# A change to a kernel

A Trainium2 kernel in Tile. Each change is traced through the code before it is run; then its result is given, and at the end why.

## The inputs

From the reference program:

~~~python
D_MODEL = 1024
BATCH = 1
SEQ = 1024
DEPTH = 1
HEAD_DIM = 64
ATTN_WIDTH = D_MODEL // 2
N_ATTN_HEADS = ATTN_WIDTH // HEAD_DIM
N_KV_HEADS = 2
GQA_GROUP = N_ATTN_HEADS // N_KV_HEADS
KV_WIDTH = N_KV_HEADS * HEAD_DIM
N_BRANCH = 3
MLP_WIDTH = D_MODEL - ATTN_WIDTH
MLP_GROUP_DIM = 64
N_MLP_GROUPS = MLP_WIDTH // MLP_GROUP_DIM
MIX_WIDTH = ATTN_WIDTH + MLP_WIDTH
IN_SIZES = (ATTN_WIDTH, KV_WIDTH, KV_WIDTH, KV_WIDTH, KV_WIDTH, KV_WIDTH, KV_WIDTH,
            N_BRANCH * N_ATTN_HEADS, MLP_WIDTH, MLP_WIDTH)
IN_WIDTH = sum(IN_SIZES)
CMP_LEN = 32
CMP_STRIDE = 16
CMP_HIDDEN = 256
SLC_LEN = 64
SLC_TOPK = 16
WINDOW = 512
QBLK = 64
CHUNK = 128
D_FF = -(-8 * D_MODEL // (3 * 256)) * 256
ALPHA = (2.0 * DEPTH) ** 0.25
BETA = (8.0 * DEPTH) ** -0.25
LN_EPS = 1e-5
NEG = -1e30
FORCED_SCORE = 1e6
kernel_name = "hymba_nsa_gmlp_deepnorm_adaln"
_first_inputs = setup_inputs
_narrow_inputs = setup_inputs
~~~

The reference program's inputs, by name, type and shape:

~~~text
x: float32 [1, 1024, 1024]
c: float32 [1, 1024]
w_ada: float32 [1, 1024, 6144]
b_ada: float32 [1, 6144]
w_in: float32 [1, 1024, 2328]
cmp_pos: float32 [1, 2, 32, 64]
cmp_w1: float32 [1, 2, 2048, 256]
cmp_w2: float32 [1, 2, 256, 64]
vn_g: float32 [1, 512]
vn_b: float32 [1, 512]
w_s: float32 [1, 8, 128, 128]
b_s: float32 [1, 8, 128]
out_g: float32 [1, 1024]
w_o: float32 [1, 1024, 1024]
ln1_g: float32 [1, 1024]
ln1_b: float32 [1, 1024]
w1: float32 [1, 1024, 2816]
w3: float32 [1, 1024, 2816]
w2: float32 [1, 2816, 1024]
ln2_g: float32 [1, 1024]
ln2_b: float32 [1, 1024]
~~~

## The kernel

This version passes the check below. Parts that the changes do not touch are left out, as marked.

~~~python
from contextlib import ExitStack
import concourse.bass as bass
import concourse.tile as tile
from concourse import mybir
from concourse.masks import make_identity
from concourse._compat import with_exitstack
F32 = mybir.dt.float32
F32R = mybir.dt.float32r
AF = mybir.ActivationFunctionType
ALU = mybir.AluOpType
AX = mybir.AxisListType.X
PSUM = bass.MemoryType.PSUM
MULT, ADD, SUB = ALU.mult, ALU.add, ALU.subtract
S = 1024
D = 1024
NT = 8
NK = 8
NH = 8
ALPHA = 2.0 ** 0.25
EPS = 1e-5
BIG = 4.0e32
SLOPE = [2.0 ** -(h + 1) for h in range(NH)]
OFF = {"q": 0, "kc": 512, "vc": 640, "ksl": 768, "vsl": 896, "kwn": 1024, "vwn": 1152, "gt": 1280, "u": 1304, "v": 1816}
NOSYNC = mybir.DependencyInfo(mybir.DependencyClass.NoSync, mybir.DependencyReason.DATA)
NB, NR = 41, 4
PMAX, LEAD, TL = 10, 50.0, 2
WO = {(1, 0): 4}
NPT = 6
GR = ((0, 1), (1, 1), (2, 1), (3, 1), (4, 2), (6, 1), (7, 1))
EO, ES = 2, 1
RL = (2, 1, 0)
PU, NVS = (1, (2, 4, 6, 7)), (1, 1, 2, 2, 2, 2, 2, 2)
UA, PK = 6, 3
def f(ap):
    return ap.bitcast(F32)
@with_exitstack
def hymba_kernel(ctx, tc, x, c, w_ada, b_ada, w_in, cmp_pos, cmp_w1, cmp_w2, vn_g, vn_b, w_s, b_s,
# ... lines 38 to 41 left out
    V_, P_, A_ = nc.vector, nc.gpsimd, nc.scalar
    dma = nc.sync.dma_start
    cst = ctx.enter_context(tc.tile_pool(name="cst", bufs=1))
    blk = ctx.enter_context(tc.tile_pool(name="blk", bufs=1))
    sml = ctx.enter_context(tc.tile_pool(name="sml", bufs=2))
    pss = ctx.enter_context(tc.tile_pool(name="pss", bufs=2, space=PSUM))
    psg = ctx.enter_context(tc.tile_pool(name="psg", bufs=4, space=PSUM))
    dram = ctx.enter_context(tc.tile_pool(name="dram", bufs=1, space=bass.MemoryType.DRAM))
    cnt, lasth, lastp, lasts = [0], [], [], []
    marks = []
    def nm_(p):
        cnt[0] += 1
        return f"{p}{cnt[0]}"
    def B(nm="b", dt=F32):
        return blk.tile([128, 1024], dt, tag="b", name=nm_(nm), bufs=NB)
    def RAW(nm="raw"):
        return blk.tile([128, 1024], F32, tag="raw", name=nm_(nm), bufs=NR)
    def H2(dt=F32, tag="h2"):
        return sml.tile([128, 512], dt, tag=tag, name=nm_(tag), bufs=NPT if tag == "pt" else 4)
    def G(nm="g"):
        return psg.tile([128, 512], F32, tag="g", name=nm_(nm), bufs=3)
    def S2(nm="s"):
        return pss.tile([128, 2, 512], F32, tag="s", name=nm_(nm))
    def order(a, b):
        tc.add_manual_dep(a.ins, b.ins.name, NOSYNC, reason="order")
        return a
    def load(o, i, la=4):
        d = dma(o, i)
        if len(marks) >= la:
            order(d, marks[-la])
        return d
    def mm3(o, lh, rh, start, stop, after=None):
        a = nc.tensor.matmul(o, lh[0], rh[0], start=start, stop=False)
        if after is not None:
            order(a, after)
        nc.tensor.matmul(o, lh[0], rh[1], start=False, stop=False)
        r = nc.tensor.matmul(o, lh[1], rh[0], start=False, stop=stop)
        if stop:
            marks.append(r)
    def rnd(e, o, i):
        if e == "A":
            A_.activation(o, i, AF.Copy)
        else:
            V_.tensor_copy(o, i)
    def sub(o, i, h):
        return V_.tensor_tensor(o, i, f(h), SUB)
    def g64(ap):
        return ap.rearrange("p (g d) -> p g d", d=64)
    def bc64(ap, n):
        return ap.unsqueeze(2).to_broadcast([128, n, 64])
    ident = cst.tile([128, 128], F32, name="ident")
    make_identity(nc, ident)
    ones = cst.tile([128, 128], F32, name="ones")
    V_.memset(ones, 1.0)
    mhalf = cst.tile([128, 1], F32, name="mhalf")
    V_.memset(mhalf, -0.5)
    def rstd(o, v, n, scale):
        V_.tensor_scalar(o, v, scale, EPS, MULT, ADD)
        lastp[:] = [P_.tensor_tensor(o, o, mhalf.to_broadcast([128, n]), ALU.pow)]
    def trans4(p, src):
        for j in range(4):
            nc.tensor.transpose(out=p[:, j * 128:(j + 1) * 128], in_=src(j), identity=ident)
    seq = [None]
    def dseq(o, i):
        d = dma(o, i)
        if seq[0] is not None:
            order(d, seq[0])
        seq[0] = d
# ... lines 110 to 114 left out
    ccol = cst.tile([128, 8], F32, name="ccol")
    V_.tensor_copy(ccol, pc[:, 0:8])
    cact = cst.tile([128, 8], F32, name="cact")
    A_.activation(cact, ccol, AF.Tanh, scale=0.5)
# ... lines 119 to 121 left out
    def load_ada(q, n):
        for k4 in range(0, NK, 4 // n):
            t = B("ada")
            tv = t.rearrange("p (k a n) -> p k a n", k=4 // n, a=2)
            for a in range(2):
                dseq(tv[:, :, a, :], w_ada[k4 * 128:(k4 + 4 // n) * 128, a * 1024 + q * 128:a * 1024 + (q + n) * 128]
                     .rearrange("(k p) n -> p k n", p=128))
            for k in range(4 // n):
                adat[q, k4 + k] = t[:, k * 256 * n:(k + 1) * 256 * n]
    def load_x(hf, j):
        xb = B("x")
        dseq(xb.rearrange("p (t n) -> p t n", t=4),
             x[hf * 512:(hf + 1) * 512, j * 256:(j + 1) * 256].rearrange("(t p) n -> p t n", p=128))
        xt.append(xb)
    def split(raw, n=1024):
        h, l = B("wH", F32R)[:, :n], B("wL", F32R)[:, :n]
        rnd("A", h, raw)
        lasts[:] = [sub(l, raw, h)]
        return h, l
    wvr, wkr, wv, wkc, lastw = [], [], [], [], []
    def load_wv(k2):
        wvr.append(B("wvr"))
        dseq(wvr[k2].rearrange("p (k n) -> p k n", k=2),
             w_in[k2 * 256:(k2 + 1) * 256, OFF["v"]:OFF["v"] + 512].rearrange("(k p) n -> p k n", p=128))
    def load_wkc(k2):
        wkr.append(RAW("wkr")[:, 0:512])
        dseq(wkr[k2].rearrange("p (k n) -> p k n", k=2),
             w_in[k2 * 256:(k2 + 1) * 256, OFF["kc"]:OFF["kc"] + 256].rearrange("(k p) n -> p k n", p=128))
    def split_start(q):
        if q % 2 == 0:
            h, l = split(wvr[q // 2])
            for i in range(2):
                wv.append((h[:, i * 512:(i + 1) * 512], l[:, i * 512:(i + 1) * 512]))
            h, l = split(wkr[q // 2], 512)
            lastw.append(lasts[0])
            for i in range(2):
                wkc.append((h[:, i * 256:(i + 1) * 256], l[:, i * 256:(i + 1) * 256]))
# ... lines 159 to 172 left out
    cols = cst.tile([128, 80], F32, name="cols")
# ... lines 174 to 176 left out
    posT = cst.tile([128, 64], F32, name="posT")
    bcol, l1g, l1b, og, bs = cols[:, 0:48], cols[:, 48:56], cols[:, 56:64], cols[:, 64:72], cols[:, 72:80]
    mod = cst.tile([128, 4, 8], F32, name="mod")
    def ada_fma(acc, w, k, k0=0):
        if k == k0:
            return V_.tensor_scalar(acc, w, cact[:, k:k + 1], None, MULT)
        return V_.scalar_tensor_tensor(acc, w, cact[:, k:k + 1], acc, MULT, ADD)
    def ada_cols(acc, m, j0, c0, n):
        r = sml.tile([128, 2, n], F32, name="adr")
# ... lines 186 to 197 left out
    def affine_split(p, sc, sh, h, l, e="V"):
        t = H2()
        A_.activation(h, p, AF.Identity, scale=sc, bias=sh)
        if e == "V":
            A_.activation(t, p, AF.Identity, scale=sc, bias=sh)
        else:
            V_.tensor_scalar(t, p, sc, sh, MULT, ADD)
        if e == "P":
            lasth[:] = [P_.tensor_tensor(l, t, f(h), SUB)]
        else:
            lasth[:] = [sub(l, t, h)]
    hH = [B("hH", F32R) for _ in range(NK)]
    hL = [B("hL", F32R) for _ in range(NK)]
    def make_t(k, hf):
        p = G("pt")
        trans4(p, lambda j: xt[hf * 4 + k // 2][:, j * 256 + k % 2 * 128:j * 256 + (k % 2 + 1) * 128])
        return p
    def make_h(k, hf, p):
        cs = slice(hf * 512, hf * 512 + 512)
        affine_split(p, mod[:, 1, k:k + 1], mod[:, 0, k:k + 1], hH[k][:, cs], hL[k][:, cs], "P" if hf else "V")
    def OT(nm="ot"):
        return psg.tile([128, 512], F32, tag="ot", name=nm_(nm), bufs=1)
    def start_mm(k, hf):
        for t in range(4):
            sl = slice(hf * 512 + t * 128, hf * 512 + (t + 1) * 128)
            mm3(acc4[t // 2][:, t % 2, :], (hH[k][:, sl], hL[k][:, sl]), wv[k], k == 0, k == NK - 1)
        for a in range(2):
            wk = [w[:, a * 128:(a + 1) * 128] for w in wkc[k]]
            cs = slice(hf * 512, hf * 512 + 512)
            mm3(acck[a], wk, (hH[k][:, cs], hL[k][:, cs]), k == 0, k == NK - 1)
    def split_w_ws(src, views, small=False):
        raw = RAW()
        rv = raw.rearrange("p (k n) -> p k n", k=NK)
# ... lines 231 to 256 left out
    def proj_ts(t, w, o):
        sl = slice(t * 128, (t + 1) * 128)
        for k in range(NK):
            mm3(o, (hH[k][:, sl], hL[k][:, sl]), w[k], k == 0, k == NK - 1)
    def proj_ws(w, hf, o):
        cs = slice(hf * 512, hf * 512 + 512)
        for k in range(NK):
            mm3(o, w[k], (hH[k][:, cs], hL[k][:, cs]), k == 0, k == NK - 1)
# ... lines 265 to 298 left out
    def v_gelu(t, o):
        if t % 2 == 0:
            vn[t // 2] = B("vn")
        A_.activation(vn[t // 2][:, (t % 2) * 512:(t % 2) * 512 + 512], o, AF.Gelu_apprx_tanh)
    def norm_v(pairs):
        st = [sml.tile([128, 32], F32, name="st") for _ in pairs]
# ... lines 305 to 324 left out
    def advance(gen, after, n):
        for _ in range(n):
            try:
                gen.send(after)
            except StopIteration:
                return
# ... lines 331 to 354 left out
    def bgstep(n=1):
        for _ in range(n):
            for q in bgs:
                if q:
                    q.pop(0)()
    def lazy(nm):
        c_ = []
        def get():
            if not c_:
                c_.append(B(nm))
            return c_[0]
        return get
    def ada_tiles(src, acc, bias=None):
        def one(k):
            t = RAW("ada")
            for a in range(2):
                load(t[:, a * 512:(a + 1) * 512], src(k, a), 3)
            if k == 0 and bias is not None:
                P_.memset(acc(), 0.0)
                load(acc()[0:1], bias, 3)
                V_.scalar_tensor_tensor(acc(), t, cact[:, 0:1], acc(), MULT, ADD)
            else:
                ada_fma(acc(), t, k)
        for k in range(NK):
            bgs[0].append(lambda k=k: one(k))
        for _ in range(3):
            bgs[0].append(lambda: None)
    rowt = {}
    def ada_row(j, nm):
        acc = lazy("acc")
        ada_tiles(lambda k, a: w_ada[k * 128:(k + 1) * 128, j * 1024 + a * 512:j * 1024 + (a + 1) * 512], acc,
                  b_ada[0:1, j * 1024:(j + 1) * 1024])
        def fin():
            o = rowt[nm] = B(nm)
            for hf in range(2):
                p = G("pr")
                nc.tensor.matmul(p, ones, acc()[:, hf * 512:hf * 512 + 512], start=True, stop=True)
                V_.tensor_scalar(o[:, hf * 512:hf * 512 + 512], p, 1.0, None, ADD)
        bgs[0].append(fin)
    ada_row(2, "g1r")
    for hf in range(2):
        acc_ = lazy("acc")
        ada_tiles(lambda k, a, hf=hf: w_ada[k * 128:(k + 1) * 128, (3 + a) * 1024 + hf * 512:(3 + a) * 1024 + (hf + 1) * 512], acc_)
        bgs[0].append(lambda hf=hf, acc_=acc_: ada_cols(acc_().rearrange("p (a n) -> p a n", a=2), 2, 3, hf * 4, 4))
    A2 = cst.tile([128, 8], F32, name="A2")
    B2 = cst.tile([128, 8], F32, name="B2")
    def fin_ab():
        V_.tensor_tensor(A2, l1g, mod[:, 3, :], MULT)
        V_.tensor_tensor(B2, l1b, mod[:, 3, :], MULT)
        V_.tensor_tensor(B2, B2, mod[:, 2, :], ADD)
    bgs[0].append(fin_ab)
    kcH = cst.tile([128, 2, 64], F32R, name="kcH")
    kcL = cst.tile([128, 2, 64], F32R, name="kcL")
    vcm = [cst.tile([128, 128], F32R, name=f"vcm{i}") for i in range(2)]
    cmps = {}
    def cmp_blk(a, q):
        bb = RAW("blk")
        bv = bb.rearrange("p (l v n) -> p l v n", l=8, v=2)
        V_.memset(bv[:, :, :, 63:64], 0.0)
        for lp in range(2):
            for kv in range(2):
                base = kT[a][kv * 64:kv * 64 + 64, q * 16 + lp:q * 16 + lp + 1]
                iv = bass.AP(tensor=base.tensor, offset=base.offset, ap=[list(base.ap[0]), [2, 8], [16, 63]])
                pv = posT[kv * 64:kv * 64 + 64, a * 32 + q * 16 + lp:a * 32 + q * 16 + lp + 15:2].unsqueeze(2).to_broadcast([64, 8, 63])
                o = bv[lp * 64:lp * 64 + 64, :, kv, 0:63]
                order((V_ if kv or lp else P_).tensor_tensor(o, iv, pv, ADD), marks[-1])
        cmps[a, q] = split(bb)
    def cmp_mm(a, q, l4):
        if q == 0 and l4 == 0:
            cmps[a] = OT("hid")
        raw = RAW()
        r0 = (q * 8 + l4) * 128
        load(raw.rearrange("p (l n) -> p l n", l=4), cmp_w1[0, a, r0:r0 + 512].rearrange("(l p) n -> p l n", p=128))
        wh = split(raw)
        for l in range(4):
            mm3(cmps[a][:, 0:256], [t[:, (l4 + l) * 128:(l4 + l + 1) * 128] for t in cmps[a, q]],
                [t[:, l * 256:(l + 1) * 256] for t in wh], q == 0 and l4 + l == 0, q == 1 and l4 + l == 7)
    def cmp_fin(a):
        cb = B("cb")
        hs, hT = cb[:, 0:256], cb[:, 256:512].rearrange("p (a n) -> p a n", a=2)
        w2a = cb[:, 512:640].rearrange("p (a d) -> p a d", a=2)
        w2d = cb[:, 640:896].rearrange("p (a z d) -> p a z d", a=2, z=2)
        load(w2a, cmp_w2[0, a].rearrange("(i p) d -> p i d", p=128))
        A_.activation(hs, cmps[a][:, 0:256], AF.Gelu_apprx_tanh)
        yield
        p = G("ph")
        for i in range(2):
            nc.tensor.transpose(out=p[:, i * 128:(i + 1) * 128], in_=hs[:, i * 128:(i + 1) * 128], identity=ident)
        V_.tensor_copy(cb[:, 256:512], p[:, 0:256])
        yield
        p = G("pk2")
        if a == 0:
            for i in range(2):
                V_.tensor_copy(w2d[:, :, i, :], w2a)
            for i in range(2):
                nc.tensor.matmul(p[:, 0:128], w2d[:, i].rearrange("p z d -> p (z d)"), hT[:, i, :], start=(i == 0), stop=(i == 1))
            kf = kcH.rearrange("p v n -> p (v n)")
            rnd("A", kf, p[:, 0:128])
            sub(kcL.rearrange("p v n -> p (v n)"), p[:, 0:128], kf)
        else:
            for i in range(2):
                nc.tensor.matmul(p[:, 0:64], hT[:, i, :], w2a[:, i, :], start=(i == 0), stop=(i == 1))
            for kv in range(2):
                src = p[kv * 64:kv * 64 + 64, 0:64]
# ... lines 459 to 464 left out
    def proj_u(t):
        if t % 2 == 0:
            yb = B("ym")
            ymb.append(yb)
            ym.extend([yb[:, 0:512], yb[:, 512:1024]])
        o = G("pu")
        proj_ts(t, wu, o)
        A_.activation(ym[t], o, AF.Gelu_apprx_tanh)
    cmp_blk(0, 0)
    for t in range(PU[0]):
        proj_u(t)
    P_.affine_select(out=wsv, in_=wsv, pattern=[[0, 8], [-1, 128]], compare_op=ALU.is_ge, fill=0.0, base=0, channel_multiplier=1)
    wsT = B("wsT")
    for a in range(2):
# ... lines 479 to 481 left out
    nv = norm_v((0, 1))
    next(nv)
    fins = [cmp_fin(a) for a in range(2)]
    m, pu = 0, PU[0]
    for a in range(2):
        for q in range(2):
            for l4 in (0, 4):
                cmp_mm(a, q, l4)
                advance(nv, lasts[0], NVS[m])
                m += 1
                if l4 == 0 and a * 2 + q < 3:
                    cmp_blk((a * 2 + q + 1) // 2, (q + 1) % 2)
                if m in PU[1]:
                    proj_u(pu)
                    pu += 1
        next(fins[a])
        if a == 1:
            next(fins[0])
    while pu < UA:
        proj_u(pu)
        pu += 1
        for g in fins[1:]:
            next(g, None)
    for g in fins:
        next(g, None)
        next(g, None)
    def gating(t2):
        vv = vn[t2].rearrange("p (n g d) -> p n g d", n=2, d=64)
        for g in range(0, 8, 4):
            o = G("psv")
            for gg in range(4):
                nc.tensor.matmul(o[:, gg * 128:(gg + 1) * 128], wsT[:, (g + gg) * 128:(g + gg + 1) * 128], vv[:, :, g + gg, :],
                                 start=True, stop=True)
            for gg in range(4):
                yv = ymb[t2].rearrange("p (n g d) -> p n g d", n=2, d=64)[:, :, g + gg, :]
                lasth[:] = [V_.scalar_tensor_tensor(yv, o[:, gg * 128:(gg + 1) * 128].rearrange("p (n d) -> p n d", d=64),
                                        bs[:, g + gg:g + gg + 1], yv, ADD, MULT)]
# ... lines 519 to 524 left out
    def rms(y, n):
        st = sml.tile([128, 16], F32, name="st8")[:, 0:n]
        sq = (H2() if n == 8 else B("sq"))[:, 0:n * 64]
        A_.activation(sq, y, AF.Square)
        V_.tensor_reduce(out=st, in_=g64(sq), op=ADD, axis=AX)
        rstd(st, st, n, 1.0 / 64)
        P_.tensor_tensor(g64(y), g64(y), bc64(st, n), MULT)
    def q_weights(pr):
        return split_w_ws(w_in, [(pr * 64, 64, 0), (pr * 64 + 256, 64, 64)], pr % 2 == 1)
    V = []
    gate = cst.tile([128, 8, 24], F32, name="gate")
    for t in range(NT):
# ... lines 537 to 547 left out
        r = sub(vv[:, :, 1, :], ov, vv[:, :, 0, :])
        A_.activation(gate[:, t, :], o[:, 256:280], AF.Tanh, scale=0.5)
        bgstep()
        if t == 0:
            nv = norm_v((2, 3))
            next(nv)
        advance(nv, r, 2)
        if t == 7:
# ... lines 556 to 558 left out
    g0 = gate[:, 0, :].rearrange("p (h b) -> p h b", b=3)[:, :, 0]
    P_.affine_select(out=g0, in_=g0, pattern=[[0, 8]], compare_op=ALU.is_ge, fill=0.0, base=-31, channel_multiplier=1)
    KHb = {(br, hf): B("KH", F32R) for br in range(2) for hf in range(2)}
    KLb = {(br, hf): B("KL", F32R) for br in range(2) for hf in range(2)}
    KH = lambda br, kv, hf: KHb[br, hf][:, kv * 512:(kv + 1) * 512]
    KL = lambda br, kv, hf: KLb[br, hf][:, kv * 512:(kv + 1) * 512]
    for br in range(2):
        if br:
            wq = q_weights(0)
        for hf in range(2):
            o = G("pk")
            proj_ws(wkw if br else wks, hf, o)
            for kv in range(2):
                ps = slice(kv * 64, kv * 64 + 64)
                po = slice(64 - kv * 64, 128 - kv * 64)
                kh = KH(br, kv, hf)
                rnd("A", kh[ps], o[ps])
                sub(KL(br, kv, hf)[ps], o[ps], kh[ps])
                dma(f(kh[po]), f(kh[ps]))
                dma(f(KL(br, kv, hf)[po]), f(KL(br, kv, hf)[ps]))
            bgstep(2)
            if br == 0 and hf == 0:
                gating(3)
            rms(ymb[br * 2 + hf], 16)
    Qb = {(kv, hf, p): B("Q", F32R) for kv in range(2) for hf in range(2) for p in range(2)}
    Q = lambda h, hf: Qb[h // 4, hf, h % 4 // 2][:, (h % 2) * 512:(h % 2) * 512 + 512]
    def q_group(pr, hf):
        o = G("pq")
        proj_ws(wq, hf, o)
        for a in range(2):
            h = pr + 4 * a
            sc = 0.125 / SLOPE[h]
            ps = slice(a * 64, a * 64 + 64)
            po = slice(64 - a * 64, 128 - a * 64)
            qt = Q(h, hf)
            A_.activation(qt[ps], o[ps], AF.Copy, scale=sc)
            V_.scalar_tensor_tensor(qt[po], o[ps], sc, f(qt[ps]), MULT, SUB)
        bgstep(2)
    for pr in range(4):
        wn = q_weights(pr + 1) if pr < 3 else None
        if pr < 3:
            q_group(pr, 0)
# ... lines 601 to 605 left out
    distw, distc = dwc[:, 0:640], dwc[:, 640:760]
    order(P_.iota(distm, pattern=[[1, 1024]], base=-896, channel_multiplier=-1, allow_small_or_imprecise_dtypes=True), marks[-2])
    P_.affine_select(out=distm, in_=distm, pattern=[[-1, 1024]], compare_op=ALU.is_ge, fill=-BIG, base=896, channel_multiplier=1)
    P_.affine_select(out=distw, in_=distm[:, 384:1024], pattern=[[1, 640]], compare_op=ALU.is_ge, fill=-BIG, base=-1,
                     channel_multiplier=-1)
    order(P_.iota(distc, pattern=[[16, 120]], base=31 - 896, channel_multiplier=-1, allow_small_or_imprecise_dtypes=True), marks[-2])
    P_.affine_select(out=distc, in_=distc, pattern=[[-16, 120]], compare_op=ALU.is_ge, fill=-BIG, base=896 - 31, channel_multiplier=1)
    def softmax(P, ps, master, slope, nm, den):
        V_.tensor_tensor_reduce(out=P, in0=ps, in1=master, scale=-slope, scalar=3.0e38, op0=ADD, op1=ALU.min, accum_out=nm)
        A_.activation(P, P, AF.Exp, scale=-1.0, bias=nm, accum_out=den)
    ORDER = list(range(NT - 1, -1, -1))
    ATT = ORDER
    units = [(i, kv, br) for i in ATT for kv in range(2) for br in (0, 2, 1)]
    Y = [None] * NT
    ots, stt, PP = {}, {}, {}
    def span(u):
        i, kv, br = u
        if br == 0:
            return 0, 64
        return (0 if br == 1 else max(0, i - 4) * 128), (i + 1) * 128
    def gcol(i, h, br):
        return gate[:, i, h * 3 + br:h * 3 + br + 1]
    def stage_a(u, hh, pre=False):
        i, kv, br = u
        hf = i // 4
        qs = slice((i % 4) * 128, (i % 4) * 128 + 128)
        lo, hi = span(u)
        if hh == 0:
            stt[u] = sml.tile([128, 3, 4], F32, name="ast", bufs=6)
        st = stt[u]
        ps = S2("ps").rearrange("p a n -> p (a n)")
        if br == 0:
            Pc = PP[u, 0] = sml.tile([128, 4, 64], F32, name="Pc", bufs=2)
            for hh in range(4):
                o = ps[:, hh * 256:hh * 256 + 256]
                ql = Q(kv * 4 + hh, hf)[:, qs]
                nc.tensor.matmul(o, ql, kcH[:, kv:kv + 1, :].to_broadcast([128, 4, 64]), start=True, stop=False)
                nc.tensor.matmul(o, ql, kcL[:, kv:kv + 1, :].to_broadcast([128, 4, 64]), start=False, stop=True)
            for hh in range(4):
                softmax(Pc[:, hh, :], ps[:, hh * 256:hh * 256 + 64], distc[:, 56 - 8 * i:120 - 8 * i], SLOPE[kv * 4 + hh],
                        st[:, 0, hh:hh + 1], st[:, 1, hh:hh + 1])
            V_.reciprocal(st[:, 2, :], st[:, 1, :])
            for hh in range(4):
                P_.tensor_scalar(Pc[:, hh, :], Pc[:, hh, :], st[:, 2, hh:hh + 1], gcol(i, kv * 4 + hh, 0), MULT, MULT)
            return
        h = kv * 4 + hh
        W = hi - lo
        cuts = []
        for kf in range(2):
# ... lines 655 to 657 left out
            if b - a < 256:
                if a == kf * 512:
                    b = a + 256
                else:
                    a = b - 256
            cuts.append((kf, ps[:, a:b], slice(a - kf * 512, b - kf * 512)))
        for kf, o, ks in cuts:
            nc.tensor.matmul(o, Q(h, hf)[:, qs], KH(br - 1, kv, kf)[:, ks], start=True, stop=False)
        for kf, o, ks in cuts:
            nc.tensor.matmul(o, Q(h, hf)[:, qs], KL(br - 1, kv, kf)[:, ks], start=False, stop=True)
        if i >= 4:
            P = (RAW("P") if pre else B("P"))[:, 0:W]
        else:
            if hh % 2 == 0:
                PP[u, "b"] = B("P")
            P = PP[u, "b"][:, (hh % 2) * 512:(hh % 2) * 512 + W]
        PP[u, hh] = P
        m = distm[:, 1024 - W:1024] if br == 1 else distw[:, 640 - W:640]
        softmax(P, ps[:, lo:hi], m, SLOPE[h], st[:, 0, hh:hh + 1], st[:, 1, hh:hh + 1])
        V_.reciprocal(st[:, 2, hh:hh + 1], st[:, 1, hh:hh + 1])
        P_.tensor_scalar(P, P, st[:, 2, hh:hh + 1], gcol(i, h, br), MULT, MULT)
    late_rms = []
    def stage_t(u, j):
# ... lines 681 to 684 left out
        if br == 0:
            for hh in range(4):
                nc.tensor.transpose(out=pt[0:64, hh * 128:(hh + 1) * 128], in_=PP[u, 0][:, hh, :], identity=ident)
            rnd("A", ph[0:64], pt[0:64])
            sub(ph[64:128], pt[0:64], ph[0:64])
            return ph, None
        trans4(pt, lambda hh: PP[u, hh][:, j * 128 - lo:(j + 1) * 128 - lo])
        pl = H2(F32R, "pt")
# ... lines 693 to 695 left out
    def stage_v(u, j, hl):
        i, kv, br = u
        if br == 0:
            ots[i, kv] = OT()
            nc.tensor.matmul(ots[i, kv], vcm[kv], hl[0], start=True, stop=False)
            return
        ot = ots[i, kv]
        vs = V[j][:, ((br - 1) * 2 + kv) * 128:((br - 1) * 2 + kv + 1) * 128]
        last = br == 1 and j == i
        nc.tensor.matmul(ot, vs, hl[0], start=False, stop=False)
        r = nc.tensor.matmul(ot, vs, hl[1], start=False, stop=last)
        if last:
            marks.append(r)
            ots[i, kv] = H2()
            A_.activation(ots[i, kv], ot, AF.Copy)
    def stage_e(i, kv):
        po = G("po")
        trans4(po, lambda hh: ots[i, kv][:, hh * 128:(hh + 1) * 128])
        if Y[i] is None:
            yb = B("y")
            Y[i - i % 2], Y[i - i % 2 + 1] = yb[:, 0:512], yb[:, 512:1024]
        V_.tensor_reduce(out=Y[i][:, kv * 256:kv * 256 + 256].rearrange("p (h d) -> p h d", d=64),
                         in_=po.rearrange("p (h z d) -> p h d z", z=2, d=64), op=ADD, axis=AX)
        if kv == 1 and i in RL:
            late_rms.append(i)
        elif kv == 1:
            rms(Y[i], 8)
    asteps, csteps = [], []
    for n, u in enumerate(units):
        lo, hi = span(u)
        w = 2.0 if u[2] == 0 else (hi - lo) / 128.0
        asteps += [(n, u, hh, w) for hh in range(1 if u[2] == 0 else 4)]
        csteps += [(n, u, j) for j in ([0] if u[2] == 0 else range(lo // 128, hi // 128))]
    na, adone, cdone, live = 5, 10.0, 0.0, 4.0
# ... lines 730 to 735 left out
    def load_wo():
        k = len(wor)
        wor.append(RAW("wor"))
        load(wor[k], w_o[k * 128:(k + 1) * 128], 3)
    def ln_stats(r):
        st6 = sml.tile([128, 2, 6], F32, name="st6")
        mv = sml.tile([128, 4], F32, name="mv")
        for a in range(2):
            V_.bn_stats(st6[:, a, :], r[:, a * 512:a * 512 + 512])
        V_.bn_aggr(mv[:, 0:2], st6)
        rstd(mv[:, 2:3], mv[:, 1:2], 1, 1.0)
        return mv
    def make_y(t):
        yH, yL = B("yH", F32R), B("yL", F32R)
        for a in range(2):
            p = G("py")
            trans4(p, lambda j: (ym[t] if a else Y[t])[:, j * 128:(j + 1) * 128])
            sl = slice(a * 512, a * 512 + 512)
            rnd("A", yH[:, sl], p)
            sub(yL[:, sl], p, yH[:, sl])
        return yH, yL
    Z = [None] * NT
    zspill = dram.tile([NT, 128, 1024], F32, name="zspill")
    X1, BOP = [None] * NK, {n: [None] * 4 for n in ("B11", "B21", "B22", "T1", "T2", "T3", "T4")}
    def halves(t):
        return t[:, 0:512], t[:, 512:1024]
    def spill_z(hf):
        for t in range(hf * 4, hf * 4 + 4):
            dma(zspill[t], Z[t])
    def affine(e, o, p, k):
        if e == "A":
            A_.activation(o, p, AF.Identity, scale=A2[:, k:k + 1], bias=B2[:, k:k + 1])
        else:
            V_.tensor_scalar(o, p, A2[:, k:k + 1], B2[:, k:k + 1], MULT, ADD)
    def make_h2a():
        for k in range(NK):
            if k % 2 == 0:
                bh, bl, bx = B("h2H", F32R), B("h2L", F32R), B("h2X")
            h, l, xx = halves(bh)[k % 2], halves(bl)[k % 2], halves(bx)[k % 2]
            p = OT("pz") if k % 2 else G("pz")
            trans4(p, lambda j: Z[4 + j][:, k * 128:(k + 1) * 128])
# ... lines 777 to 780 left out
            BOP["B21" if k >= 4 else "B11"][k % 4] = (h, l)
            yield
        spill_z(1)
    def make_h2b():
        for i in range(4):
# ... lines 786 to 788 left out
            for k in (i, 4 + i):
# ... lines 790 to 792 left out
                affine("A", xx, p, k)
                xs.append(xx)
                if k >= 4:
                    h, l = halves(bh)[i % 2], halves(bl)[i % 2]
                    affine("A", h, p, k)
                    sub(l, xx, h)
                    BOP["B22"][i] = (h, l)
            ta, tb = B("ta"), B("tb")
            (t1, t3), (t2, t4) = halves(ta), halves(tb)
            V_.tensor_tensor(t1, xs[0], X1[i], SUB)
            V_.tensor_tensor(t3, xs[1], xs[0], SUB)
            V_.tensor_tensor(t2, xs[1], t1, SUB)
            V_.tensor_tensor(t4, X1[4 + i], t2, SUB)
            for t, (n0, n1) in ((tb, ("T2", "T4")), (ta, ("T1", "T3"))):
                h, l = split(t)
                for n, hh, ll in zip((n0, n1), halves(h), halves(l)):
                    BOP[n][i] = (hh, ll)
            yield
        spill_z(0)
    def advance_h2(n=1):
        for _ in range(n):
            if h2gen:
                next(h2gen[0], None)
    def split_wo(k):
        if k >= len(wor):
            load_wo()
        h, l = B("woH", F32R), B("woL", F32R)
        A_.activation(h, wor[k], AF.Copy, scale=og[:, k:k + 1])
        V_.scalar_tensor_tensor(l, wor[k], og[:, k:k + 1], f(h), MULT, SUB)
        wo.append((h, l))
    h2gen = []
    groups = [(ORDER[0:2], [1] * 8)] + [([t], [8]) for t in ORDER[2:6]] + [(ORDER[6:8], [2, 2, 1, 1, 1, 1])]
    def out_proj(ts, chunks, ys, os_):
        k0 = 0
        for kn in chunks:
            for (yH, yL), o in zip(ys, os_):
                for hf in range(2):
                    cs = slice(hf * 512, hf * 512 + 512)
                    for k in range(k0, k0 + kn):
                        ks = slice(k * 128, k * 128 + 128)
                        mm3(o[:, hf, :], (yH[:, ks], yL[:, ks]), (wo[k][0][:, cs], wo[k][1][:, cs]), k == 0, k == NK - 1)
                    if kn > 1:
                        advance_h2()
            k0 += kn
            yield
    os0, early, first = [], None, None
    def start_wo():
        nonlocal first
        ts = groups[0][0]
        split_wo(0)
        ys = [make_y(ts[0])]
        yield
        ys.append(make_y(ts[1]))
        yield
        os0[:] = [S2("pwo") for t in ts]
        first = out_proj(*groups[0], ys, os0)
        for k in range(1, NK):
            split_wo(k)
            next(first)
            yield
    NC_ = len(csteps)
    for n in range(NC_ + TL):
        if n < NC_:
            un, u, j = csteps[n]
            if u[2] == 0 and (u[0], u[1]) in WO:
                for k in range(WO[u[0], u[1]]):
                    load_wo()
            while na < len(asteps):
                an, au, hh, w = asteps[na]
                if an > un and (live >= PMAX or adone - cdone >= LEAD):
                    break
                stage_a(au, hh)
                adone += w
                live += (au[2] != 0) * (1.0 if au[0] >= 4 else 0.5)
                na += 1
            tq.append((u, j, stage_t(u, j)))
        if n >= TL:
            u, j, hl = tq.pop(0)
            stage_v(u, j, hl)
            cdone += 2.0 if u[2] == 0 else 4.0
            if u[2] and (j + 1) * 128 == span(u)[1]:
                live -= 4.0 if u[0] >= 4 else 2.0
                if u[2] == 1:
                    eq.append((n + 2, u[0], u[1]))
        if n >= NC_ - EO and early is None:
            early = start_wo()
        if early and n >= NC_ - EO and (n - NC_ + EO) % ES == 0:
            next(early, None)
        while eq and (n >= eq[0][0] or n == NC_ + TL - 1):
            _, i, kv = eq.pop(0)
            stage_e(i, kv)
    for i in late_rms:
        rms(Y[i], 8)
    ada_row(5, "g2r")
    for _ in early:
        pass
    for n_, (ts, chunks) in enumerate(groups):
        for t in ts:
            Z[t] = B("z")
            load(Z[t], x[t * 128:(t + 1) * 128])
        if n_:
            os_ = [S2("pwo") for t in ts]
# ... lines 895 to 897 left out
        for _ in first:
            pass
        if n_ < len(groups) - 1:
            ynext = [make_y(t) for t in groups[n_ + 1][0]]
        bgstep(4)
        for t, o in zip(ts, os_):
            z = Z[t]
            for a in range(2):
                hs = slice(a * 512, a * 512 + 512)
                v = H2()
                V_.tensor_tensor(v, o[:, a, :], rowt["g1r"][:, hs], MULT)
                V_.scalar_tensor_tensor(z[:, hs], z[:, hs], ALPHA, v, MULT, ADD)
            mv = ln_stats(z)
            V_.tensor_scalar(z, z, mv[:, 0:1], mv[:, 2:3], SUB, MULT)
        if t == 4:
            h2gen.append(make_h2a())
    advance_h2(100)
    h2gen[:] = [make_h2b()]
    NP = 11
    DN = ("P1", "P5", "P2", "P3", "P6", "P7", "P4")
    comb = {(i, p): dram.tile([128, 1024], F32, name=f"comb{i}_{p}") for i in DN for p in range(NP)}
    def put(i, p, side, src):
        dma(comb[i, p][:, side * 512:side * 512 + 512], src)
    def w2_sums(p):
        (b11, b12), (b21, b22) = r = [halves(RAW("w2r")) for _ in range(2)]
        for z in range(2):
            load(r[z][0], w2[(2 * p + z) * 128:(2 * p + z + 1) * 128, 0:512], 8)
            load(r[z][1], w2[(2 * p + z) * 128:(2 * p + z + 1) * 128, 512:1024], 8)
            for a in range(2):
                P_.tensor_tensor(r[z][a], r[z][a], rowt["g2r"][:, a * 512:a * 512 + 512], MULT)
        (t1, t3), (t2, t4) = halves(B("wt")), halves(B("wt"))
        V_.tensor_tensor(t1, b12, b11, SUB)
        V_.tensor_tensor(t3, b22, b12, SUB)
        V_.tensor_tensor(t2, b22, t1, SUB)
        V_.tensor_tensor(t4, b21, t2, SUB)
        for i, b in zip(("P1", "P2", "P3", "P4", "P5", "P6", "P7"), (b11, b21, b22, t4, t1, t2, t3)):
            put(i, p, 1, b)
    ops, silu, keep, acts = {}, {}, {}, {}
    def load_w(src, ff):
        raw = RAW()
        load(raw.rearrange("p (k n) -> p k n", k=NK), src[:, ff * 128:(ff + 1) * 128].rearrange("(k p) n -> p k n", p=128), 8)
        return raw
    def pieces(h, l, o=0):
        return [(h[:, o + i * 128:o + (i + 1) * 128], l[:, o + i * 128:o + (i + 1) * 128]) for i in range(4)]
    raws = {}
    def prep1(p, w):
        r = load_w((w1, w3)[w], 2 * p)
        if (p, w) not in steps[:NE]:
            raws[p, w] = r
        h, l = split(r)
        ops[p, w] = {"A11": pieces(h, l), "A12": pieces(h, l, 512)}
    def prep2(p, w):
        r1, r2 = raws.pop((p, w), None), load_w((w1, w3)[w], 2 * p + 1)
        if r1 is None:
            r1 = load_w((w1, w3)[w], 2 * p)
        (a11, a12), (a21, a22) = halves(r1), halves(r2)
        sa, sb = B("sa"), B("sb")
        (s1, s2), (s3, s4) = halves(sa), halves(sb)
        V_.tensor_tensor(s1, a21, a22, ADD)
        V_.tensor_tensor(s2, s1, a11, SUB)
# ... lines 958 to 964 left out
        w22 = B("w22", F32R)
        h, l = halves(w22)
        rnd("A", h, a22)
        sub(l, a22, h)
        o["A22"] = pieces(h, l)
    def prod(o, a, b, start=True):
        for i in range(4):
            (lh, ll), (rh, rl) = a[i], b[i]
            nc.tensor.matmul(o, lh, rh, start=start and i == 0, stop=False, skip_group_check=not start)
            nc.tensor.matmul(o, lh, rl, start=False, stop=False, skip_group_check=not start)
            r = nc.tensor.matmul(o, ll, rh, start=False, stop=i == 3, skip_group_check=not start)
        marks.append(r)
    def act_out(p, w, q, c):
        if w == 0:
            s = silu[p, q] = H2()
            A_.activation(s, c, AF.Silu)
        else:
            s = silu.pop((p, q))
            V_.tensor_tensor(s, s, c, MULT)
            a = acts.setdefault(p, {})
# ... lines 985 to 987 left out
            if q == 1:
                (s1, s3), (s2, s4) = a["s"] = halves(B("as")), halves(B("as"))
                V_.tensor_tensor(s1, a[1], a[3], ADD)
                V_.tensor_tensor(s3, a[0], a[1], SUB)
                V_.tensor_tensor(s2, s1, a[0], SUB)
                for i, t in (("P5", s1), ("P6", s2), ("P7", s3)):
                    put(i, p, 0, t)
            if q == 2:
# ... lines 996 to 998 left out
    def up_first(p, w):
        o = ops[p, w]
        a = G("pa")
        prod(a, o["A11"], BOP["B11"])
        p1 = keep[p, w] = H2(F32, "pt")
        A_.activation(p1, a, AF.Copy)
        return a
    def up_second(p, w, a):
        prod(a, ops[p, w]["A12"], BOP["B21"], False)
        act_out(p, w, 0, a)
    def up_rest(p, w, a):
        o, p1 = ops[p, w], keep.pop((p, w))
        b = (OT if (2 * p + w) % 2 else G)("pb")
        cd = S2("pcd")
        c, d = cd[:, 0, :], cd[:, 1, :]
        prod(b, o["S2"], BOP["T2"])
        V_.tensor_tensor(p1, p1, b, ADD)
        prod(c, o["S1"], BOP["T1"])
        p5 = H2(F32, "pt")
        A_.activation(p5, c, AF.Copy)
        if a is not None:
            up_second(p, w, a)
        prod(d, o["S3"], BOP["T3"])
        p7 = H2(F32, "pt")
        A_.activation(p7, d, AF.Copy)
        P_.tensor_tensor(p5, p5, p7, ADD)
        prod(c, o["S4"], BOP["B22"], False)
        P_.tensor_tensor(p5, p5, p1, ADD)
        act_out(p, w, 3, p5)
        V_.tensor_tensor(p7, p1, c, ADD)
        act_out(p, w, 1, p7)
        prod(d, o["A22"], BOP["T4"], False)
        V_.tensor_tensor(p1, p1, d, ADD)
        act_out(p, w, 2, p1)
    steps = [(p, w) for p in range(NP) for w in range(2)]
    NE = 4
    for n in range(NE):
        prep1(*steps[n])
    prep2(*steps[0])
    prep2(*steps[1])
    for n in range(NE):
        up_second(*steps[n], up_first(*steps[n]))
        advance_h2()
    advance_h2(100)
    for n, s in enumerate(steps):
        if 1 < n + 1 < len(steps):
            if n + 1 >= NE:
                prep1(*steps[n + 1])
            prep2(*steps[n + 1])
        if s[1] == 0:
            w2_sums(s[0])
        up_rest(*s, up_first(*s) if n >= NE else None)
    R = [B("r") for _ in range(NT)]
    lag, lab = B("lag"), B("lab")
    load(lag, ln1_g[0:1].to_broadcast([128, 1024]))
    P_.tensor_scalar(lag, lag, ALPHA, 0.0, MULT, ADD)
    load(lab, ln1_b[0:1].to_broadcast([128, 1024]))
    P_.tensor_scalar(lab, lab, ALPHA, 0.0, MULT, ADD)
    for t in (4, 5, 6, 7, 0, 1, 2, 3):
        load(R[t], zspill[t])
        P_.tensor_tensor(R[t], R[t], lag, MULT)
        P_.tensor_tensor(R[t], R[t], lab, ADD)
    l2 = []
    def norm_out(t, on_dve):
        st6 = sml.tile([128, 2, 6], F32, name="st6")
        mv = sml.tile([128, 4], F32, name="mv")
        for a, h in enumerate(halves(R[t])):
            V_.bn_stats(st6[:, a, :], h)
        V_.bn_aggr(mv[:, 0:2], st6)
        rstd(mv[:, 2:3], mv[:, 1:2], 1, 1.0)
        z = B("zo")
        if not on_dve:
            P_.tensor_scalar(mv[:, 3:4], mv[:, 0:1], mv[:, 2:3], -1.0, MULT, MULT)
            A_.activation(z, R[t], AF.Identity, scale=mv[:, 2:3], bias=mv[:, 3:4])
            V_.tensor_tensor(z, z, l2[0], MULT)
            P_.tensor_tensor(z, z, l2[1], ADD)
            dma(out[t * 128:(t + 1) * 128], z)
            return
        hs = [slice(a * 512, a * 512 + 512) for a in range(2)]
        for h in hs:
            V_.scalar_tensor_tensor(z[:, h], R[t][:, h], mv[:, 0:1], l2[0][:, h], SUB, MULT)
        for h in hs:
            V_.scalar_tensor_tensor(z[:, h], z[:, h], mv[:, 2:3], l2[1][:, h], MULT, ADD)
            dma(out[t * 128:(t + 1) * 128, h], z[:, h])
    seq2 = [(i, p) for i in DN for p in range(NP)]
    ops2 = {}
    def prep_down(n):
        if n < len(seq2):
            raw = RAW("cr")
            dma(raw, comb[seq2[n]])
            ops2[seq2[n]] = split(raw)
    def down(i, p, t, o, cont):
        h, l = ops2[i, p]
        ts_ = slice(t * 128, t * 128 + 128)
        for n, (x_, y_) in enumerate(((h, h), (h, l), (l, h))):
            r = nc.tensor.matmul(o, x_[:, ts_], y_[:, 512:1024], start=not cont and p == 0 and n == 0, stop=p == NP - 1 and n == 2,
                                 skip_group_check=cont)
        if p == NP - 1:
            marks.append(r)
    def add(e, o, a, b):
        e.tensor_tensor(o, a, b, ADD)
    def small():
        return [h for _ in range(2) for h in halves(B("sn"))]
    bX = bY = None
    LA2, LAST = 4, 6
    for n in range(LA2):
        prep_down(n)
    for n, (i, p) in enumerate(seq2):
        prep_down(n + LA2)
        if p == 0:
            cont = i in ("P2", "P3", "P4")
            if i in ("P1", "P6"):
                bX = [s2[:, a, :] for s2 in (S2("px"), S2("px")) for a in range(2)]
            elif i in ("P5", "P7"):
                bY = [G("py2"), G("py2"), G("py2"), OT("py2")]
            o = bX if i in ("P1", "P2", "P6") else bY
        if i == "P4" and p >= NP - LAST:
            continue
        for t in range(4):
            down(i, p, t, o[t], cont)
        if p < NP - 1:
            continue
        if i in ("P1", "P5"):
            sn = small()
            if i == "P1":
                p1s = sn
            else:
                p5s = sn
            for t in range(4):
                A_.activation(sn[t], o[t], AF.Copy)
        for t in range(4):
            (c11, c12), (c21, c22) = halves(R[4 + t]), halves(R[t])
            if i == "P2":
                add(V_, c11, c11, o[t])
            elif i == "P3":
                add(V_, c12, c12, o[t])
            elif i == "P6":
                add(V_, p1s[t], p1s[t], o[t])
                add(V_, c12, c12, p1s[t])
            elif i == "P7":
                add(V_, c22, c22, o[t])
        if i == "P3":
            for v in (ln2_g, ln2_b):
                l2.append(B("l2"))
                load(l2[-1], v[0:1].to_broadcast([128, 1024]))
        if i == "P6":
            for t in range(4):
                norm_out(4 + t, False)
            for t in range(4):
                c21, c22 = halves(R[t])
                add(P_, p5s[t], p5s[t], p1s[t])
                add(P_, c22, c22, p5s[t])
                add(P_, c21, c21, p1s[t])
    for t in range(4):
        for p in range(NP - LAST, NP):
            down("P4", p, t, o[t], True)
        c21 = halves(R[t])[0]
        add(V_, c21, c21, o[t])
        norm_out(t, t >= 2)
_INS = ["x", "c", "w_ada", "b_ada", "w_in", "cmp_pos", "cmp_w1", "cmp_w2", "vn_g", "vn_b", "w_s", "b_s",
        "out_g", "w_o", "ln1_g", "ln1_b", "w1", "w3", "w2", "ln2_g", "ln2_b"]
def kernel(**inputs):
    import numpy as _np
    import concourse.bacc as _bacc
    from concourse.bass_utils import run_bass_kernel_spmd as _run
    nc = _bacc.Bacc("TRN2", target_bir_lowering=False, num_devices=1)
    arrays, args = {}, []
    for name in _INS:
        a = _np.ascontiguousarray(inputs[name])
        arrays[f"in_{name}"] = a
        args.append(nc.dram_tensor(f"in_{name}", a.shape, mybir.dt.from_np(a.dtype), kind="ExternalInput").ap())
    o = nc.dram_tensor("out_0", (1, S, D), F32, kind="ExternalOutput").ap()
    with tile.TileContext(nc, schedule_with_timeline_sim=True) as tc:
        hymba_kernel(tc, *args, o)
    r = _run(nc, [arrays], core_ids=[0])
    return r.results[0]["out_0"]
~~~

## The check

Each version is built for the chip and then run in the instruction-level simulator with its race detector on. The run must end, and the outputs must be finite and agree with the reference within bounds. A version can fail by a data race, a semaphore race, a deadlock, NaN or inf, wrong values, a read of memory that it has not written, or a refusal by the build. The simulator fills memory that was never written with NaN and refuses most reads of bytes that still belong to an earlier tile. Tile gives a tile its slot at its first write; tiles of one tag take their slots in the order in which the code first writes them, while other ready work may be reordered; a deadlock over slots is found when the kernel is built. The race detector takes semaphore waits and drains, with what follows from them, as order. Queue order serves between TensorE's matmuls and transposes, except in the row-tile case below; on another engine it does not order a compute instruction's write after an earlier compute instruction's read, whatever the distance. It also counts as data races, when nothing orders them, two engines on one PSUM bank and 32-partition quadrant, reads included; two matmuls from different row tiles of one tiling mode into one bank and quadrant; and two Pool instructions in which different Q7 cores both read or both write the same 16 partitions, the cores being counted from each operand's start partition. A wait on an engine's compute instruction covers its earlier compute instructions. Most reads of SBUF or PSUM bytes last written under another tensor's name are refused, padding included.

## Change 1, to the kernel above

~~~diff
--- before.py
+++ after.py
@@ -1054,30 +1054,52 @@
     P_.tensor_scalar(lag, lag, ALPHA, 0.0, MULT, ADD)
     load(lab, ln1_b[0:1].to_broadcast([128, 1024]))
     P_.tensor_scalar(lab, lab, ALPHA, 0.0, MULT, ADD)
-    for t in (4, 5, 6, 7, 0, 1, 2, 3):
-        load(R[t], zspill[t])
-        P_.tensor_tensor(R[t], R[t], lag, MULT)
-        P_.tensor_tensor(R[t], R[t], lab, ADD)
     l2 = []
-    def norm_out(t, on_dve):
-        st6 = sml.tile([128, 2, 6], F32, name="st6")
-        mv = sml.tile([128, 4], F32, name="mv")
-        for a, h in enumerate(halves(R[t])):
-            V_.bn_stats(st6[:, a, :], h)
-        V_.bn_aggr(mv[:, 0:2], st6)
-        rstd(mv[:, 2:3], mv[:, 1:2], 1, 1.0)
+    HS = [slice(a * 512, a * 512 + 512) for a in range(2)]
+    lastm = [None]
+    stb = B("stb")
+    def at(ins):
+        return order(ins, lastm[0]) if lastm[0] is not None else ins
+    def add(o, b):
+        at(V_.tensor_tensor(o, o, b, ADD))
+    rows_in = [4, 5, 6, 7, 0, 1, 2, 3]
+    def row_in():
+        if rows_in:
+            t = rows_in.pop(0)
+            dma(R[t], zspill[t])
+    def residual(t):
+        row_in()
+        at(V_.tensor_tensor(R[t], R[t], lag, MULT))
+        yield
+        add(R[t], lab)
+        yield
+    def stats(t, a, st={}):
+        if t not in st:
+            st[t] = stb[:, t * 32:t * 32 + 12].rearrange("p (a n) -> p a n", a=2), stb[:, t * 32 + 16:t * 32 + 20]
+        st6, mv = st[t]
+        at(V_.bn_stats(st6[:, a, :], R[t][:, HS[a]]))
+        if a == 0:
+            V_.bn_aggr(mv[:, 0:2], st6)
+            rstd(mv[:, 2:3], mv[:, 1:2], 1, 1.0)
+        return mv
+    def norm_slow(t):
+        mv = stats(t, 0)
+        yield
+        P_.tensor_scalar(mv[:, 3:4], mv[:, 0:1], mv[:, 2:3], -1.0, MULT, MULT)
         z = B("zo")
-        if not on_dve:
-            P_.tensor_scalar(mv[:, 3:4], mv[:, 0:1], mv[:, 2:3], -1.0, MULT, MULT)
-            A_.activation(z, R[t], AF.Identity, scale=mv[:, 2:3], bias=mv[:, 3:4])
-            V_.tensor_tensor(z, z, l2[0], MULT)
-            P_.tensor_tensor(z, z, l2[1], ADD)
-            dma(out[t * 128:(t + 1) * 128], z)
-            return
-        hs = [slice(a * 512, a * 512 + 512) for a in range(2)]
-        for h in hs:
+        at(A_.activation(z, R[t], AF.Identity, scale=mv[:, 2:3], bias=mv[:, 3:4]))
+        yield
+        at(V_.tensor_tensor(z, z, l2[0], MULT))
+        yield
+        at(P_.tensor_tensor(z, z, l2[1], ADD))
+        dma(out[t * 128:(t + 1) * 128], z)
+        yield
+    def norm_fast(t):
+        mv = stats(t, 0)
+        z = B("zo")
+        for h in HS[::-1]:
             V_.scalar_tensor_tensor(z[:, h], R[t][:, h], mv[:, 0:1], l2[0][:, h], SUB, MULT)
-        for h in hs:
+        for h in HS[::-1]:
             V_.scalar_tensor_tensor(z[:, h], z[:, h], mv[:, 2:3], l2[1][:, h], MULT, ADD)
             dma(out[t * 128:(t + 1) * 128, h], z[:, h])
     seq2 = [(i, p) for i in DN for p in range(NP)]
@@ -1091,18 +1113,32 @@
         h, l = ops2[i, p]
         ts_ = slice(t * 128, t * 128 + 128)
         for n, (x_, y_) in enumerate(((h, h), (h, l), (l, h))):
-            r = nc.tensor.matmul(o, x_[:, ts_], y_[:, 512:1024], start=not cont and p == 0 and n == 0, stop=p == NP - 1 and n == 2,
-                                 skip_group_check=cont)
-        if p == NP - 1:
-            marks.append(r)
-    def add(e, o, a, b):
-        e.tensor_tensor(o, a, b, ADD)
+            lastm[0] = nc.tensor.matmul(o, x_[:, ts_], y_[:, 512:1024], start=not cont and p == 0 and n == 0,
+                                        stop=p == NP - 1 and n == 2, skip_group_check=cont)
     def small():
         return [h for _ in range(2) for h in halves(B("sn"))]
+    todo = []
+    def later(*fs):
+        for f_ in fs:
+            todo.append(f_() if callable(f_) else f_)
+    def step():
+        while todo:
+            try:
+                next(todo[0])
+                return
+            except StopIteration:
+                todo.pop(0)
+    def one(o, b):
+        add(o, b)
+        yield
     bX = bY = None
     LA2, LAST = 4, 6
     for n in range(LA2):
         prep_down(n)
+    row_in()
+    row_in()
+    for t in range(4):
+        later(residual(4 + t))
     for n, (i, p) in enumerate(seq2):
         prep_down(n + LA2)
         if p == 0:
@@ -1113,48 +1149,63 @@
                 bY = [G("py2"), G("py2"), G("py2"), OT("py2")]
             o = bX if i in ("P1", "P2", "P6") else bY
         if i == "P4" and p >= NP - LAST:
+            step()
             continue
         for t in range(4):
             down(i, p, t, o[t], cont)
+        step()
         if p < NP - 1:
             continue
         if i in ("P1", "P5"):
             sn = small()
+            for t in range(4):
+                A_.activation(sn[t], o[t], AF.Copy)
             if i == "P1":
                 p1s = sn
+                for t in range(4):
+                    later(residual(t), one(R[t][:, HS[0]], sn[t]), one(R[t][:, HS[1]], sn[t]), one(R[4 + t][:, HS[1]], sn[t]))
             else:
-                p5s = sn
-            for t in range(4):
-                A_.activation(sn[t], o[t], AF.Copy)
+                for t in range(4):
+                    later(one(R[t][:, HS[1]], sn[t]))
         for t in range(4):
             (c11, c12), (c21, c22) = halves(R[4 + t]), halves(R[t])
             if i == "P2":
-                add(V_, c11, c11, o[t])
+                add(c11, o[t])
             elif i == "P3":
-                add(V_, c12, c12, o[t])
-            elif i == "P6":
-                add(V_, p1s[t], p1s[t], o[t])
-                add(V_, c12, c12, p1s[t])
+                add(c12, o[t])
             elif i == "P7":
-                add(V_, c22, c22, o[t])
+                add(c22, o[t])
         if i == "P3":
             for v in (ln2_g, ln2_b):
                 l2.append(B("l2"))
                 load(l2[-1], v[0:1].to_broadcast([128, 1024]))
         if i == "P6":
+            while todo:
+                step()
+            def end1(t, o=o):
+                add(R[4 + t][:, HS[1]], o[t])
+                stats(4 + t, 1)
+                yield
             for t in range(4):
-                norm_out(4 + t, False)
+                add(R[t][:, HS[1]], o[t])
             for t in range(4):
-                c21, c22 = halves(R[t])
-                add(P_, p5s[t], p5s[t], p1s[t])
-                add(P_, c22, c22, p5s[t])
-                add(P_, c21, c21, p1s[t])
+                later(end1(t), norm_slow(4 + t))
+            for t in range(4):
+                later(one(R[t][:, HS[0]], o[t]))
+        if i == "P7":
+            for t in range(4):
+                stats(t, 1)
+    while todo:
+        step()
     for t in range(4):
         for p in range(NP - LAST, NP):
             down("P4", p, t, o[t], True)
-        c21 = halves(R[t])[0]
-        add(V_, c21, c21, o[t])
-        norm_out(t, t >= 2)
+        add(R[t][:, HS[0]], o[t])
+        if t < 2:
+            for _ in norm_slow(t):
+                pass
+        else:
+            norm_fast(t)
 _INS = ["x", "c", "w_ada", "b_ada", "w_in", "cmp_pos", "cmp_w1", "cmp_w2", "vn_g", "vn_b", "w_s", "b_s",
         "out_g", "w_o", "ln1_g", "ln1_b", "w1", "w3", "w2", "ln2_g", "ln2_b"]
 def kernel(**inputs):
~~~

### Trace

1. The diff, hunk by hunk.
- Hunk 1: removes the Pool residual loop on `R[t]` and `norm_out`. Adds `stb = B("stb")` (tag "b"), `at` (a NoSync order edge to the last matmul), `add` on VectorE, `row_in`, `residual`, `stats`, `norm_slow` and `norm_fast`. The statistics move from `sml` tiles to slices of `stb`.
- Hunk 2: `down` stores each matmul in `lastm[0]` and no longer appends to `marks`. Adds the queue `todo` with `later`, `step` and `one`. Two `row_in()` calls are made and four `residual(4 + t)` are queued.
- Hunk 3: `step()` after each `(i, p)`. The sums of P1, P5 and P6 go straight into halves of `R`. At P6 the queue is drained, then `end1`, `norm_slow(4 + t)` and reads of `bX` are queued. At P7 `stats(t, 1)` is called. The tail calls `norm_slow` or `norm_fast`.

2. Does `later` accept its arguments? They are generator objects, which are not callable, so `todo.append(f_)` stores them unstarted. `step` runs one generator to its next `yield`. On `StopIteration` it pops and continues with the next one, so each call does one piece of work while the queue is not empty.

3. Is each `R[t]` loaded before it is read? `rows_in` is 4, 5, 6, 7, 0, 1, 2, 3. The first two calls load rows 4 and 5.
- `residual(4)` loads row 6, `residual(5)` row 7, `residual(6)` row 0, `residual(7)` row 1.
- These need 8 steps and P1 offers 11 (p = 0..10).
- `residual(0)` loads row 2 and `residual(1)` loads row 3. After that the list is empty.

Each row is loaded two residuals before its own multiply. `zspill` was written by `spill_z(1)` and `spill_z(0)`, and Tile tracks the DRAM tile.

4. Does the multiply by `lag` precede every add into a row? A sum added before it would be scaled wrongly.
- After P1 the queue gets, per t, `residual(t)` (2 steps) and three `one` (3 steps): 20 steps. After P5 it gets 4 more: 24.
- P5 gives 11 steps, P2 gives 11, P3 finishes the last 2. In each t, `residual(t)` comes before the adds to `R[t]`.
- The direct adds at P2 and P3 touch `R[4 + t]`, whose residuals ended in P1.
- The direct adds into `R[t]` start at P6, after `while todo: step()`.

The order holds for all eight rows.

5. Do the sums match the passing code? There, c11 gets P2's bank, c12 gets P3's bank plus P1 + P6, c21 gets P1 + P6 plus P4's bank, and c22 gets P7's bank plus P5 + P1 + P6. In the new code:
- `R[4+t][:, HS[0]]`: P2's bank.
- `R[4+t][:, HS[1]]`: `sn` of P1, P3's bank, and P6 in `end1`.
- `R[t][:, HS[0]]`: `sn` of P1, P6 through `one`, and P4's bank in the tail.
- `R[t][:, HS[1]]`: `sn` of P1, `sn` of P5, P6 directly, and P7's bank.

The terms agree. Each add has at most one PSUM input, which VectorE allows.

6. Are the deferred reads of `bX` safe? `end1(t, o=o)` binds P6's list as a default, and `one(R[t][:, HS[0]], o[t])` evaluates `o[t]` at the call. No `S2` tile is allocated after P6, since P7 and P4 use `bY`. The two slots of tag "s" stay with P6's tiles until these reads finish. The queue after P6 holds 4 × (1 + 4) + 4 = 24 steps. P7 gives 11 and P4 gives 11, and the final `while todo` runs the last 2 before the tail.

7. Who writes `stb` before it is read? For row t, `st6` is columns t·32..t·32+11 as [2, 6], and `mv` is columns t·32+16..t·32+19. For t = 7 the last column is 243, inside 1024.
- Row 4: `end1(0)` adds P6 to the upper half, then `stats(4, 1)` writes `st6[:, 1, :]`. Next `norm_slow(4)` calls `stats(4, 0)`, which writes `st6[:, 0, :]`. The lower half has been final since P2. `if a == 0:` then runs `bn_aggr` over 12 written columns.
- Rows 5, 6 and 7 follow the same pair order in the queue.
- Rows 0..3: `stats(t, 1)` runs at the end of P7, after `add(c22, o[t])`, the last term of the upper half. `stats(t, 0)` runs in the tail, after `add(R[t][:, HS[0]], o[t])`.

`bn_aggr` writes `mv[:, 0:2]`, `rstd` writes `mv[:, 2:3]`, and Pool writes `mv[:, 3:4]` before the activation reads it as bias. No unwritten column is read. The default `st={}` is made anew each time the kernel function defines `stats`.

8. Pool neighbours: the `pow` in `rstd` writes `mv[:, 2:3]` and the next Pool `tensor_scalar` reads it. Both cover partitions 0..127 from partition 0, so each Q7 core keeps its own 16 partitions. The Trainium skill, GPSIMD Engine Reference, warns of stale reads only where a different core wrote the partitions. All accesses are on tiles, so Tile emits the waits.

9. `l2` is loaded at the end of P3. Its first use is in `norm_slow(4)`, during P7. `load` uses `marks[-4]`, which now names an older matmul from `prod`, an edge to an earlier instruction.

10. Can `at` close a cycle? `lastm[0]` is always a matmul traced before the instruction that gets the edge, so every edge points backwards in program order. First call: `residual(4)` runs in the `step()` after `down("P1", 0, 3, ...)`, so `lastm[0]` is set. In the tail, `add` follows `down("P4", 10, t, ...)`, which it depends on anyway.

11. Can the slots of tag "b" (41) run out? The peak in this phase:
- `R`: 8
- `lag`, `lab`: 2
- `stb`: 1
- `ops2`: entries n..n+4, 10 tiles
- `sn`: 4
- `l2`: 2
- `zo`: up to 4 if none is released early

That is 31. `BOP` is released after the last `up_rest`. `R` tiles are now first written later than in the passing code, which lowers the pressure at the start. Each allocation in program order finds a slot whose readers were traced earlier. The same test holds for PSUM: P6's `S2` tiles wait on P2's adds, and P7's `G` and `OT` tiles wait on P3's adds, all traced before them. No pool grows.

12. PSUM groups: the `start`, `stop` and `skip_group_check` arguments of `down` are unchanged. The ScalarE copies to `sn` sit between P1 and P2, and between P5 and P3, as before. P7's add reads `bY` before P4 continues onto it. Same-bank accesses by two engines lie within one tile, which Tile serialises.

13. Weighing. No fault was found that is certain. The riskiest new access is `bn_aggr(mv[:, 0:2], st6)` on the shared `stb`, which needs the a = 1 half first. It is closed by `later(end1(t), norm_slow(4 + t))` for rows 4..7 and by `stats(t, 1)` under `if i == "P7":` for rows 0..3. The remaining risk is a scheduling cycle from the added order edges, which step 10 found to point backwards only. The version is expected to pass.

Verdict before the run: it passes the check (chance of passing: 88 in 100).

### Result

The version passed the check. It also gave the right result on a Trainium2 chip.

## Why change 1 passed

A near version deadlocked:

~~~text
DeadlockException: Deadlock detected!
Tile st6_11263 (needed by I-11265, InstBNStats from kernel.py::1079) is waiting for a slot of tag 'st6' (without tag= or offset=, a tile's tag is its name) of pool 'sml' (bufs=2); all of that tag's slots are held by st6_11257, st6_11260.
If the tiles on a line above must be live at the same time, raise bufs= for their tag or give some of them another tag.
  line 1221, in kernel: with tile.TileContext(nc, schedule_with_timeline_sim=True) as tc:
~~~

From that version to this one:

~~~diff
--- before.py
+++ after.py
@@ -1058,4 +1058,5 @@
     HS = [slice(a * 512, a * 512 + 512) for a in range(2)]
     lastm = [None]
+    stb = B("stb")
     def at(ins):
         return order(ins, lastm[0]) if lastm[0] is not None else ins
@@ -1075,5 +1076,5 @@
     def stats(t, a, st={}):
         if t not in st:
-            st[t] = sml.tile([128, 2, 6], F32, name="st6"), sml.tile([128, 4], F32, name="mv")
+            st[t] = stb[:, t * 32:t * 32 + 12].rearrange("p (a n) -> p a n", a=2), stb[:, t * 32 + 16:t * 32 + 20]
         st6, mv = st[t]
         at(V_.bn_stats(st6[:, a, :], R[t][:, HS[a]]))
~~~

The weak place is the lifetime of the statistics. `stats(t, 1)` under `if i == "P7":` writes `st6[:, 1, :]` for rows 0 to 3, and their `bn_aggr` comes only in the tail, so at least four sets are live together (row 6's `st6`, opened at P7's last step, is a fifth). `stb = B("stb")` carries this: one tile of tag "b", 32 columns per row, last column 243 of 1024, no slot needed per row.

The near version took `st6` and `mv` from `sml` (bufs=2). The deciding rule is the checker's: tiles of one tag are first written in code order. P7's 11 steps end at `end1(2)`, so `st6` is first written for rows 4, 5, 6, 0, 1, 2, 3, 7, but `mv` for rows 4, 5, 6, 7, 0, 1, 2, 3. The message names st6_11257 and st6_11260 as holders and st6_11263 as waiting, likely rows 0, 1 and 2. The likely cycle: row 0's `bn_aggr` frees a slot but follows row 7's `bn_aggr`, which needs row 7's `st6`, which follows row 2's.

The kernel before the change takes the same two tiles from `sml` in `norm_out`. There both `bn_stats` and `bn_aggr` run in one call, so in code order each `st6` is finished before the next is written. The chip run confirms the values.

The trace in hindsight. Step 7 decided it: each row owns its columns of `stb`, with both halves written before `bn_aggr`; step 11 counted `stb` as one slot. No step asked how many rows' statistics are live together, which is what stopped the near version, and step 13 ranked the `bn_aggr` read as riskiest instead.

Step 3, "Each row is loaded two residuals before its own multiply", is false for rows 4 and 5: both load before any residual runs. The counts 24 and 243 recount correctly, and the terms of step 11 add up to 31, but two of them are too low for the tail: the P4 entries p = 5 to 10 of `ops2` all wait for it, which is 12 tiles and not 10, and eight `zo` tiles, not 4, could be live if none is released early. By then `lag`, `lab` and `sn` have been read for the last time, so the bound there is 8 + 1 + 12 + 2 + 8 = 31, still below 41. Step 11's 31 assumed that earlier "b" tiles were released, some of them in left-out lines (`act_out`, `prep2`). The result settles that doubt and the one about a cycle from `at`.

To carry over. When a change separates a tile's first write from its last read through a deferred queue, count the tiles of that tag that are live together against `bufs`, and compare the first-write order across the tags involved.
